# A change to a kernel

A Trainium2 kernel in Tile for eight cores. Each change is traced through the code before it is run; then its result is given, and at the end why.

## The inputs

From the reference program:

~~~python
D_MODEL = 1024
BATCH = 1
SEQ = 2048
DEPTH = 1
HEAD_DIM = 64
D_ATTN = D_MODEL // 2
D_RWKV = D_MODEL - D_ATTN
N_Q_HEADS = D_ATTN // HEAD_DIM
N_KV_HEADS = max(1, N_Q_HEADS // 4)
Q_PER_KV = N_Q_HEADS // N_KV_HEADS
D_KV = N_KV_HEADS * HEAD_DIM
WINDOW = 128
BLOCK = 128
N_BUCKETS = 32
MAX_DISTANCE = 128
N_RWKV_HEADS = D_RWKV // HEAD_DIM
LORA_DECAY = 64
LORA_ICLR = 64
LORA_GATE = 128
RWKV_COLS = 3 * D_RWKV + LORA_DECAY + LORA_ICLR + LORA_GATE
RWKV_SPLITS = (D_RWKV, 2 * D_RWKV, 3 * D_RWKV, 3 * D_RWKV + LORA_DECAY, 3 * D_RWKV + LORA_DECAY + LORA_ICLR)
D_IN = D_ATTN + 2 * D_KV + RWKV_COLS
D_FF = 4 * D_MODEL
CONV_WIDTH = 3
NORM_EPS = 1e-6
GN_EPS = 64e-5
NEG_INF = -1e30
kernel_name = "hymba_swa_sink_rwkv7_convffn_sandwich"
_drawn_inputs = setup_float32
def setup_float32(seed: int = 0) -> dict:
    key = jax.random.key(0)
    ks = jax.random.split(key, 24)
    L = DEPTH
    nrm = lambda k, shape, s: jax.random.normal(k, shape, jnp.float32) * s
    return {
        "x": jax.random.normal(ks[0], (BATCH, SEQ, D_MODEL), jnp.float32),
        "norm_mix_pre": 1.0 + nrm(ks[1], (L, D_MODEL), 0.02),
        "norm_mix_post": 1.0 + nrm(ks[2], (L, D_MODEL), 0.02),
        "norm_ffn_pre": 1.0 + nrm(ks[3], (L, D_MODEL), 0.02),
        "norm_ffn_post": 1.0 + nrm(ks[4], (L, D_MODEL), 0.02),
        "w_in": nrm(ks[5], (L, D_MODEL, D_IN), D_MODEL ** -0.5),
        "rel_bias": nrm(ks[6], (N_BUCKETS, N_Q_HEADS), 0.5),
        "sinks": nrm(ks[7], (L, N_Q_HEADS), 0.5),
        "rwkv_shift_mix": jax.random.uniform(ks[8], (L, RWKV_COLS), jnp.float32),
        "w0": jax.random.uniform(ks[9], (L, D_RWKV), jnp.float32, -5.0, 0.0),
        "w_decay_up": nrm(ks[10], (L, LORA_DECAY, D_RWKV), 0.5 * LORA_DECAY ** -0.5),
        "a0": nrm(ks[11], (L, D_RWKV), 0.1),
        "w_iclr_up": nrm(ks[12], (L, LORA_ICLR, D_RWKV), 0.5 * LORA_ICLR ** -0.5),
        "w_gate_up": nrm(ks[13], (L, LORA_GATE, D_RWKV), LORA_GATE ** -0.5),
        "k_k": 0.85 + nrm(ks[14], (L, D_RWKV), 0.05),
        "k_a": 1.0 + nrm(ks[15], (L, D_RWKV), 0.05),
        "r_k": nrm(ks[16], (L, N_RWKV_HEADS, HEAD_DIM), 0.1),
        "ln_x_g": 1.0 + nrm(ks[17], (L, D_RWKV), 0.02),
        "ln_x_b": nrm(ks[18], (L, D_RWKV), 0.02),
        "w_out": nrm(ks[19], (L, D_MODEL, D_MODEL), D_MODEL ** -0.5),
        "w_ffn_up": nrm(ks[20], (L, D_MODEL, 2 * D_FF), D_MODEL ** -0.5),
        "conv_w": nrm(ks[21], (L, CONV_WIDTH, 2 * D_FF), CONV_WIDTH ** -0.5),
        "conv_b": nrm(ks[22], (L, 2 * D_FF), 0.02),
        "w_ffn_down": nrm(ks[23], (L, D_FF, D_MODEL), D_FF ** -0.5),
    }
def setup_float32(seed=0):
    import zlib
    import numpy as np
    out = dict(_drawn_inputs(seed))
    spreads = {}
    factors = {'norm_mix_post': 3.38,
     'norm_ffn_pre': 3.603,
     'norm_ffn_post': 17.528,
     'sinks': 43.048,
     'ln_x_g': 3.685,
     'ln_x_b': 3.771,
     'conv_b': 3.479}
    for name, (base, spread) in spreads.items():
        noise = np.random.default_rng([zlib.crc32(name.encode()), seed]).standard_normal(out[name].shape)
        drawn = base * np.exp(spread * noise) if base else spread * noise
        out[name] = __import__('jax').numpy.asarray(drawn.astype(out[name].dtype))
    for name, factor in factors.items():
        out[name] = (out[name] * factor).astype(out[name].dtype)
    return out
def setup_inputs():
    return {k: jnp.asarray(v).astype(jnp.bfloat16) for k, v in setup_float32(0).items()}
~~~

## The kernel

This version passes the check below. Parts that the changes do not touch are left out, as marked.

~~~python
import numpy as np
import concourse.bass as bass
import concourse.tile as tile
from concourse import mybir
BF = mybir.dt.bfloat16
F32 = mybir.dt.float32
AF = mybir.ActivationFunctionType
ALU = mybir.AluOpType
AX = mybir.AxisListType
GROUP = [list(range(8))]
KAPPA = float(np.exp(-0.5))
NEG = -1e30
def input_shard_spec():
    return {}
def _constants():
    ident = np.eye(128, dtype=np.float32)
    bones = np.kron(np.eye(2), np.ones((64, 64))).astype(np.float32)
    center = ident - bones / 64.0
    i = np.arange(64)
    strict_u = np.tile((i[:, None] < i[None, :]).astype(np.float32), (2, 1))
    incl_u = np.tile((i[:, None] <= i[None, :]).astype(np.float32), (2, 1))
    strict_l = np.tile((i[:, None] > i[None, :]).astype(np.float32), (2, 1))
    eye2 = np.tile(np.eye(64, dtype=np.float32), (2, 1))
    return np.concatenate([ident, bones, bones / 64.0, center, strict_u, incl_u, -strict_l, eye2, -strict_u, -incl_u], axis=1)
# ... lines 25 to 38 left out
def kernel(tc, ins, outs):
# ... lines 40 to 50 left out
    scratch = nc.dram_tensor("bias_scratch", (128 * 3072 + 3072,), BF)
    pid = nc.partition_id()
    W = lambda n: ins[n][0]
    x_all = ins["x"][0]
    from contextlib import ExitStack
    with ExitStack() as top:
        P = top.enter_context
        per = P(tc.tile_pool(name="per", bufs=1))
        ring = P(tc.tile_pool(name="ring", bufs=2))
        psum = P(tc.tile_pool(name="psum", bufs=5, space=bass.MemoryType.PSUM))
        uid = [0]
        def T(pool, shape, dt, name):
            return pool.tile(shape, dt, name=name, tag=name)
# ... lines 64 to 66 left out
        def table(name):
            pl = nc.scalar.preload_act_table_set(name)
            for a in acts:
                tc.add_manual_dep(pl.ins, a.ins.name, order, reason="table set")
            acts.clear()
            loaded[0] = pl
        def act_fn(o_, i_, func, **kw):
            a = nc.scalar.activation(o_, i_, func, **kw)
            tc.add_manual_dep(a.ins, loaded[0].ins.name, order, reason="table set")
            acts.append(a)
        def PS(shape, dt=F32):
            uid[0] += 1
            return psum.tile(shape, dt, name="ps%d" % uid[0], tag="ps")
        def PA(shape, dt=F32):
            uid[0] += 1
            return psum.tile(shape, dt, name="pa%d" % uid[0], tag="pa", bufs=3)
# ... lines 83 to 88 left out
        ident = sl["ident"]
# ... lines 90 to 93 left out
        x2 = T(per, [128, 2, 1024], BF, "x2")
# ... lines 95 to 99 left out
        mx = mixctx.enter_context(tc.tile_pool(name="mx", bufs=1))
        mx2 = mixctx.enter_context(tc.tile_pool(name="mx2", bufs=2))
        s1ctx = ExitStack()
        s1 = s1ctx.enter_context(tc.tile_pool(name="s1", bufs=1))
        x_halo = s1.tile([128, 1024], BF, name="x_halo", tag="tC")
# ... lines 105 to 116 left out
        def load_row(eng, n):
            r0, k = rows[n]
            src = ins[n][0]
            if n == "r_k":
                src = src.rearrange("(a b) d -> a (b d)", b=2)
            else:
                src = src.rearrange("(n p) -> n p", p=128)
            eng.dma_start(prow[r0:r0 + k, :], src)
# ... lines 125 to 130 left out
        w_rv = ring.tile([128, 8, 512], BF, name="w_rv", tag="wu")
        w_att = T(mx, [128, 8, 768], BF, "w_att")
        w_in_src = W("w_in").rearrange("(k p) n -> p k n", p=128)
        def load_w(c0, c1):
            d0 = c0 if c0 < 1024 else c0 - 512
            nc.sync.dma_start(w_rw[:, :, d0:d0 + c1 - c0], w_in_src[:, :, 768 + c0:768 + c1])
# ... lines 137 to 175 left out
        def rsqrt_mean(pool, ss, scale, name, n=1):
            lg = pool.tile([128, n], F32, name=name + "l", tag="rsl", bufs=4)
            rs = pool.tile([128, n], F32, name=name + "r", tag="rsr", bufs=4)
            act_fn(lg[:], ss, AF.Ln, bias=epsn[:, 0:1], scale=scale)
            act_fn(rs[:], lg[:], AF.Exp, scale=-0.5)
            return rs
        MIX, W0, A0, KK, KA, RK, LG, LB, NM, NF = 0, 14, 18, 22, 26, 30, 34, 38, 42, 50
        hT = T(mx, [128, 8, 384], BF, "hT")
        def norm_t(src, dst, gain0, flag=None, after=None):
            junk = mx2.tile([128, 1024], BF, name="h", tag="h")
            ss = mx2.tile([128, 1], F32, name="ss", tag="ss")
            sq_ = nc.scalar.activation(junk[:], src, AF.Square, accum_out=ss[:])
            if after is not None:
                tc.add_manual_dep(sq_.ins, after.ins.name, order, reason="both row scales first")
            rs = rsqrt_mean(mx2, ss[:], 1.0 / 1024, "n")
            dg = mx2.tile([128, 128], BF, name="dg", tag="dg")
# ... lines 192 to 210 left out
        pp = PA([128, 64], BF)
        nc.tensor.transpose(pp[:, 0:58], prow[:], ident[0:58, 0:58])
        nc.vector.tensor_copy(par[:, 0:58], pp[:, 0:58])
        pcf = T(mx, [128, 2], F32, "pcf")
# ... lines 215 to 218 left out
        omm = T(mx, [128, 14], F32, "omm")
        nc.vector.tensor_scalar(omm[:], par[:, MIX:MIX + 14], -1.0, 1.0, ALU.mult, ALU.add)
        oka = T(s1, [128, 4], F32, "oka")
        nc.vector.tensor_scalar(oka[:], par[:, KA:KA + 4], -1.0, 1.0, ALU.mult, ALU.add)
        brk = T(mx, [128, 4, 128], BF, "brk")
        for p in range(4):
            nc.vector.tensor_scalar(brk[:, p], sl["bones"], par[:, RK + p:RK + p + 1], None, ALU.mult)
        table("sigmoid_and_others")
        def shift_mm(m):
            ps = (PA if 8 <= m < 11 else PS)([128, 257])
            w, c = (w_rv, m - 8) if 8 <= m < 12 else (w_rw, m if m < 8 else m - 4)
            for k in range(8):
                nc.tensor.matmul(ps[:], w[:, k, c * 128:(c + 1) * 128], hT[:, k, 127:384], start=(k == 0), stop=(k == 7))
            return ps
        def shift_scale(m, ps, eng=None):
            tmp = mx2.tile([128, 256], F32, name="shtmp", tag="shtmp")
            if eng is None:
                nc.scalar.activation(tmp[:], ps[:, 1:257], AF.Identity, scale=omm[:, m:m + 1])
            else:
                eng.tensor_scalar(tmp[:], ps[:, 1:257], omm[:, m:m + 1], None, ALU.mult)
            return tmp
        def shift_mix(m, ps, dst, eng=None, tmp=None):
            if tmp is None:
                tmp = shift_scale(m, ps, eng)
            nc.vector.scalar_tensor_tensor(dst, ps[:, 0:256], par[:, MIX + m:MIX + m + 1], tmp[:], ALU.mult, ALU.add)
        def shifted(m, dst):
            shift_mix(m, shift_mm(m), dst)
        def query_mm(j, ps=None, ks=range(8)):
            if ps is None:
                ps = PS([128, 256])
            for k in ks:
                nc.tensor.matmul(ps[:], w_att[:, k, j * 128:(j + 1) * 128], hT[:, k, 128:384], start=(k == 0), stop=(k == 7))
            return ps
        def query_out(j, ps):
            nc.scalar.activation(qz[0:64, j, 0, :], ps[0:64, :], AF.Identity, scale=0.125)
            nc.scalar.activation(qz[64:128, j, 1, :], ps[64:128, :], AF.Identity, scale=0.125)
        f2 = lambda t: t.rearrange("p a b -> p (a b)")
        v16 = lambda t: t[:].rearrange("p a (c b) -> p (a c) b", b=64)
        H = lambda hp: slice(hp * 64, hp * 64 + 64)
# ... lines 258 to 269 left out
        sqk = s1.tile([128, 4, 256], BF, name="sqk", tag="tB")
        rn = s1.tile([128, 4, 256], BF, name="rn", tag="tC")
        kp = T(s1, [128, 4, 256], BF, "kp")
        PP = T(s1, [128, 16, 65], BF, "PP")
        Pi = T(s1, [128, 16, 64], BF, "Pi")
        PT = T(mx, [128, 16], F32, "PT")
        nc.gpsimd.memset(PP[:, :, 0:1], 1.0)
        def keys(p):
            shifted(4 + p, kT[:, p])
            nc.vector.tensor_scalar(kkr[:, p], kT[:, p], par[:, KK + p:KK + p + 1], None, ALU.mult)
        def low_rank(p):
            ps = PS([128, 2, 256])
            nc.tensor.matmul(ps[:, 0], wdp[:, p * 128:(p + 1) * 128], L1[:], start=True, stop=True)
            nc.tensor.matmul(ps[:, 1], wap[:, p * 128:(p + 1) * 128], L1[:], start=True, stop=True)
            act_fn(thw[:, p], ps[:, 0], AF.Sigmoid, bias=par[:, W0 + p:W0 + p + 1])
            act_fn(tha[:, p], ps[:, 1], AF.Sigmoid, bias=par[:, A0 + p:A0 + p + 1])
        def decay(p):
            nc.vector.tensor_tensor_scan(cs[:, p * 256:(p + 1) * 256], f2(seg16[:])[:, 0:256], thw[:, p], 0.0, ALU.mult, ALU.add)
        def sq_keys(q):
            nc.vector.tensor_tensor(sqk[:, 2 * q:2 * q + 2], kkr[:, 2 * q:2 * q + 2], kkr[:, 2 * q:2 * q + 2], ALU.mult)
# ... lines 290 to 310 left out
        def key_norm(q):
            ps = PA([128, 512])
            nc.tensor.matmul(ps[:], sl["bones"], f2(sqk[:, 2 * q:2 * q + 2]), start=True, stop=True)
            lgt = T(s1, [128, 512], F32, "lgt%d" % q)
            nc.vector.tensor_scalar(lgt[:], ps[:], 1e-24, None, ALU.max)
            lgts.append(lgt)
        def key_rsqrt(q):
            act_fn(lgts[q][:], lgts[q][:], AF.Ln, scale=float(2.0 ** 20))
            act_fn(f2(rn[:, 2 * q:2 * q + 2]), lgts[q][:], AF.Exp, scale=-0.5, bias=epsn[:, 2:3])
        Bt = T(mx, [128, 16, 64], BF, "Bt")
        Kt = T(mx, [128, 16, 64], BF, "Kt")
        AR = T(mx, [128, 4, 2, 2, 128], BF, "AR")
# ... lines 323 to 342 left out
        nc.gpsimd.tensor_tensor(kp[:], tha[:], bc4(par[:, KA:KA + 4]), ALU.mult)
        nc.gpsimd.tensor_tensor(kp[:], kp[:], bc4(oka[:]), ALU.add)
        nc.gpsimd.tensor_tensor(kp[:], kp[:], kT[:], ALU.mult)
        nc.gpsimd.tensor_tensor(Kt[:], v16(kp), Pi[:], ALU.mult)
# ... lines 347 to 365 left out
        def bias_rows():
            ps = PA([8, 384])
            nc.tensor.matmul(ps[:], rb[:], oh[:], start=True, stop=True)
            nc.vector.tensor_tensor(brow[:], ps[:], ohn[:], ALU.add)
            nc.sync.dma_start(bass.AP(scratch, 0, [[384, 8], [3072, 128], [1, 384]]), brow[:].unsqueeze(1).broadcast_to([8, 128, 384]))
            nc.sync.dma_start(bias1[:], bass.AP(scratch, 127, [[3071, 128], [384, 8], [1, 256]]))
        def conv_params():
            cp_ = PA([128, 256], BF)
            for j in range(2):
                nc.tensor.transpose(cp_[:, j * 128:(j + 1) * 128], crow[:, j, :], ident)
            nc.vector.tensor_copy(cpar[:], cp_[:])
        XA = [T(mx, [128, 2, 4, 128], BF, "XA%d" % c) for c in range(2)]
# ... lines 378 to 384 left out
        def key_mm(g, ps, ks):
            for k in ks:
                nc.tensor.matmul(ps[:], wkd[:, k, g].rearrange("p a d -> p (a d)"), hT[:, k, :], start=(k == 0), stop=(k == 7))
        def key_out(g, ps):
            nc.scalar.copy(akT[:, g], ps[:])
        def value_proj(t):
            ps = PA([128, 128])
            for k in range(8):
                nc.tensor.matmul(ps[:], hT[:, k, t * 128:(t + 1) * 128], w_att[:, k, 640:768], start=(k == 0), stop=(k == 7))
            return lambda: nc.scalar.copy(avt[:, t].rearrange("p (g a d) -> p g a d", g=2, a=2), ps[:].rearrange("p (g d) -> p g d", g=2).unsqueeze(2).broadcast_to([128, 2, 2, 64]))
        soft, spsum, vtile = {}, {}, {}
        def score(b, j, pool):
            ps = pool([128, 2, 256])
            for g in range(2):
                nc.tensor.matmul(ps[:, g], qz[:, j, g, b * 128:(b + 1) * 128], akT[:, j // 2, b * 128:b * 128 + 256], start=True, stop=False)
                nc.tensor.matmul(ps[:, g], ident, bias1[:, j * 2 + g, :], start=False, stop=(b == 1))
                if b == 0:
                    nc.tensor.matmul(ps[:, g, 0:128], ident, pcn[:], start=False, stop=True)
            spsum[b, j] = ps
        def softmax(b, j):
            if j == 0:
                soft[b] = [T(s2, [128, 8, 256], BF, "Pm%d" % b)] + [T(s2, [128, 8], F32, "%s%d" % (n, b)) for n in ("mm", "nm", "sm", "sk")]
            Pm, mm, nm, sm, sk = soft[b]
            ps = spsum[b, j]
            h2_ = slice(j * 2, j * 2 + 2)
            nc.vector.tensor_reduce(mm[:, h2_], ps[:], AX.X, ALU.max)
            nc.vector.tensor_tensor(mm[:, h2_], mm[:, h2_], sinks[:, h2_], ALU.max)
            nc.vector.tensor_scalar(nm[:, h2_], mm[:, h2_], -1.0, None, ALU.mult)
            for g in range(2):
                i = j * 2 + g
                act_fn(Pm[:, i], ps[:, g], AF.Exp, bias=nm[:, i:i + 1], accum_out=sm[:, i:i + 1])
        def sinks_of(b):
            Pm, mm, nm, sm, sk = soft[b]
            nc.vector.tensor_tensor(sk[:], nm[:], sinks[:], ALU.add)
            act_fn(sk[:], sk[:], AF.Exp)
        def sums(b):
            Pm, mm, nm, sm, sk = soft[b]
            nc.vector.tensor_tensor(sm[:], sm[:], sk[:], ALU.add)
            nc.vector.reciprocal(sm[:], sm[:])
        def normalise(b):
            Pm, mm, nm, sm, sk = soft[b]
            nc.gpsimd.tensor_tensor(Pm[:, 5:8], Pm[:, 5:8], sm[:, 5:8].unsqueeze(2).broadcast_to([128, 3, 256]), ALU.mult)
            for i in range(5):
                nc.vector.tensor_scalar(Pm[:, i], Pm[:, i], sm[:, i:i + 1], None, ALU.mult)
        def turn(b, g):
            tp = PA([128, 2, 4, 128], BF)
            for kb in range(2):
                for j in range(4):
                    nc.tensor.transpose(tp[:, kb, j, :], soft[b][0][:, g * 4 + j, kb * 128:(kb + 1) * 128], ident)
            ptb = mx2.tile([128, 2, 512], BF, name="ptb", tag="ptb")
            (nc.vector.tensor_copy if g else nc.scalar.copy)(ptb[:], tp[:].rearrange("p a b c -> p a (b c)"))
            vtile[b, g] = ptb
        def values(b, g):
            ptb = vtile[b, g]
            ps = PA([128, 512])
            for kb in range(2):
                nc.tensor.matmul(ps[:], avt[:, b + kb, g * 128:(g + 1) * 128], ptb[:, kb], start=(kb == 0), stop=(kb == 1))
            for hp in range(2):
                (nc.vector.tensor_copy if g else nc.scalar.copy)(attnT[H(hp), 2 * g:2 * g + 2, b * 128:(b + 1) * 128], ps[H(hp), :].rearrange("p (j h q) -> p j h q", j=2, h=2)[:, :, hp])
        def warm(n):
            ps = PS([128, 512])
            for _ in range(n):
                nc.tensor.matmul(ps[:], ident, cst[:, 0:512], start=True, stop=True)
        def gate_rows():
            for q in range(2):
                ps = PA([128, 2, 256])
                for i in range(2):
                    p = q * 2 + i
                    nc.tensor.matmul(ps[:, i], wgp[:, p * 128:(p + 1) * 128], L2[:], start=True, stop=True)
                nc.scalar.copy(gate[:, q * 2:q * 2 + 2], ps[:])
            nc.gpsimd.tensor_tensor(vT[:], vT[:], gate[:], ALU.mult)
            nc.gpsimd.tensor_tensor(G1[:], gate[:], bc4(par[:, LG:LG + 4]), ALU.mult)
            nc.gpsimd.tensor_tensor(G2[:], gate[:], bc4(par[:, LB:LB + 4]), ALU.mult)
        def bonus(q):
            ps = PS([128, 512])
            for i in range(2):
                nc.tensor.matmul(ps[:, i * 256:(i + 1) * 256], brk[:, 2 * q + i], rk[:, 2 * q + i], start=True, stop=True)
            def out_part():
                bt = mx2.tile([128, 512], BF, name="bt", tag="ob")
                g2 = f2(G2[:, 2 * q:2 * q + 2])
                nc.vector.tensor_tensor(bt[:], ps[:], f2(vT[:, 2 * q:2 * q + 2]), ALU.mult)
                nc.vector.tensor_tensor(g2, g2, bt[:], ALU.add)
            return out_part
        def go(w, n=1):
            for _ in range(n):
                next(w, None)
        s1ctx.close()
        s2ctx = ExitStack()
        s2 = s2ctx.enter_context(tc.tile_pool(name="s2", bufs=1, reuse_waits="tile"))
        attnT = T(s2, [128, 4, 256], BF, "attnT")
        groups = [(cj, hp) for cj in range(2) for hp in range(2)]
        LQb, LQk, Ln_, WY = {}, {}, {}, {}
        nmask = sl["nmask"].unsqueeze(1).broadcast_to([128, 4, 128])
        mask2 = cst[:, 512:640].unsqueeze(1).broadcast_to([128, 4, 128])
        wo_a = T(s2, [128, 4, 1024], BF, "wo_a")
        wo_r = T(s2, [128, 4, 1024], BF, "wo_r")
        nc.sync.dma_start(wo_a[:], W("w_out")[0:512].rearrange("(j p) n -> p j n", p=128))
        nc.sync.dma_start(wo_r[:], W("w_out")[512:1024].rearrange("(j p) n -> p j n", p=128))
        e4 = sl["eye2"].unsqueeze(1).broadcast_to([128, 4, 64])
        cur = {}
        cs_ = lambda cp: slice(cp * 64, cp * 64 + 64)
        def chunk_systems(g):
            cj, hp = g
# ... lines 488 to 494 left out
            for p in range(4):
                for cp in range(2):
                    nc.tensor.matmul(bps[H(cp), p, :], Bt[H(hp), p * 4 + cj * 2 + cp, :], AR[H(hp), p, cj, :, cs_(cp)], start=True, stop=True)
            LQb[g] = T(s2, [128, 4, 128], BF, "LQb%d%d" % g)
            Ln_[g] = T(s2, [128, 4, 64], BF, "Ln%d%d" % g)
            nc.vector.tensor_tensor(Ln_[g][:], lps[:], sl["sl"].unsqueeze(1).broadcast_to([128, 4, 64]), ALU.mult)
            nc.vector.tensor_tensor(LQb[g][:], bps[:], nmask, ALU.mult)
        def key_systems(g):
            cj, hp = g
            kps = PS([128, 4, 128])
            for p in range(4):
                for cp in range(2):
                    nc.tensor.matmul(kps[H(cp), p, :], Kt[H(hp), p * 4 + cj * 2 + cp, :], AR[H(hp), p, cj, :, cs_(cp)], start=True, stop=True)
            LQk[g] = T(s2, [128, 4, 128], BF, "LQk%d%d" % g)
            nc.scalar.copy(LQk[g][:], kps[:])
            nc.gpsimd.tensor_tensor(LQk[g][:], LQk[g][:], mask2, ALU.mult)
        def inverse_start(g):
            pq = s2.tile([128, 2, 4, 64], BF, name="pq%d%d" % g, tag="pq%d%d" % g, bufs=2)
            nc.gpsimd.tensor_tensor(pq[:, 1], LQb[g][:, :, 0:64], e4, ALU.add)
            cur[g] = (Ln_[g], LQb[g][:, :, 0:64], None, pq)
        def square(g, it):
            pn, pt, both, nt = cur[g]
            pw = None
            if it < 5:
# ... lines 519 to 525 left out
                pw = s2.tile([128, 4, 64], BF, name="pw%d%d" % g, tag="pw%d%d" % g, bufs=2)
# ... lines 527 to 536 left out
            else:
                pq = s2.tile([128, 2, 4, 64], BF, name="pq%d%d" % g, tag="pq%d%d" % g, bufs=2)
            if it < 4:
                (nc.vector.tensor_copy if g[1] else nc.scalar.copy)(pq[:, 0], ps[:, :, 0])
            if it > 0:
                nc.vector.tensor_tensor(pq[:, 1], ps[:, :, 1], nt[:, 1], ALU.add)
            cur[g] = (pw, pq[:, 0], pq, pq)
        def token_major(src_of, dst, how):
            ps = PA([128, 4, 128], F32 if how == "center" else BF)
            for p in range(4):
                if how == "center":
                    nc.tensor.matmul(ps[:, p, :], src_of(p), sl["center"], start=True, stop=True)
                else:
                    nc.tensor.transpose(ps[:, p, :], src_of(p), ident)
            if how == "center":
                nc.scalar.copy(dst, ps[:])
            elif how == "negate":
                nc.vector.tensor_scalar(dst, ps[:], -1.0, None, ALU.mult)
            else:
                nc.vector.tensor_copy(dst, ps[:])
        ch = lambda t, cj: (lambda p: t[:, p * 4 + cj * 2:p * 4 + cj * 2 + 2, :].rearrange("q a b -> q (a b)"))
        def a_values(g):
            cj, hp = g
            ps = PS([128, 4, 64])
            for p in range(4):
                for cp in range(2):
                    s = H(cp)
                    nc.tensor.matmul(ps[s, p, :], LQk[g][s, p, 0:64], Vtk[s, cj, p, H(hp)], start=True, stop=True)
            nc.scalar.copy(XA[cj][:, hp, :, 64:128], ps[:])
        def weave_copies():
            for cj in range(2):
# ... lines 568 to 570 left out
                yield
                ps = PA([128, 4, 128], BF)
                for p in range(4):
                    nc.tensor.transpose(ps[:, p, :], AR[:, p, cj, 0], ident)
                nc.vector.tensor_copy(XA[cj][:, :, :, 0:64].rearrange("q h p k -> q p h k"), ps[:].rearrange("q p (h k) -> q p h k", h=2))
                yield
# ... lines 577 to 580 left out
        for i, g in enumerate(groups):
            chunk_systems(g)
            inverse_start(g)
            if i == 1:
                k0 = PS([128, 384])
                key_mm(0, k0, range(4))
            elif i == 2:
                key_mm(0, k0, range(4, 8))
                key_out(0, k0)
        for it in range(6):
# ... lines 591 to 598 left out
            if it == 0:
                q2 = PA([128, 256])
                query_mm(2, q2)
                for g in groups:
                    key_systems(g)
                q3 = PA([128, 256])
                query_mm(3, q3)
                bias_rows()
                query_out(2, q2)
                query_out(3, q3)
            elif it == 2:
                go(wcopy, 1)
            elif it == 4:
                value_proj(1)()
            elif it == 5:
                gate_rows()
                value_proj(2)()
        for g in groups:
            cj, hp = g
            ws = PS([128, 4, 128])
            for p in range(4):
                for cp in range(2):
                    s = H(cp)
                    nc.tensor.matmul(ws[s, p, :], cur[g][3][s, 1, p, :], XA[cj][s, hp, p, :], start=True, stop=True)
            WY[g] = T(s2, [128, 4, 128], BF, "WY%d%d" % g)
            if hp:
                nc.scalar.copy(WY[g][:], ws[:])
            else:
                nc.vector.tensor_copy(WY[g][:], ws[:])
        U, QT, EZs = {}, {}, {}
        Q2 = T(s2, [128, 4, 256], BF, "Q2")
        Oloc = T(s2, [128, 4, 256], F32, "Oloc")
        PTv = PT[:].rearrange("q (p c) -> q p c", p=4)
        ARc = lambda c: AR[:, :, c // 2, 1, (c % 2) * 64:(c % 2) * 64 + 64]
        scaled = lambda o_, i_, c, n: nc.vector.tensor_tensor(o_, i_, PTv[:, :, c:c + 1].broadcast_to([128, 4, n]), ALU.mult)
        def transition(c):
            cj, cp = c // 2, c % 2
            s = H(cp)
            ds = PS([128, 4, 128])
            for p in range(4):
                for hp in range(2):
                    g, h = (cj, hp), H(hp)
                    b_ = Btk[s, cj, p, h]
                    w_ = WY[g][s, p, 0:64]
                    nc.tensor.matmul(ds[h, p, 0:64], b_ if c == 0 else w_, w_ if c == 0 else b_, start=True, stop=False)
                    nc.tensor.matmul(ds[h, p, 0:64], sl["eye2"][s], sl["eye2"][s], start=False, stop=True)
                    nc.tensor.matmul(ds[h, p, 64:128], b_, WY[g][s, p, 64:128], start=True, stop=False)
                    nc.tensor.matmul(ds[h, p, 64:128], Ktk[s, cj, p, h], Vtk[s, cj, p, h], start=False, stop=True)
            if c == 0:
                EZs[1] = T(s2, [128, 4, 128], BF, "EZ1")
                scaled(EZs[1][:], ds[:], 0, 128)
            else:
                U[c] = T(s2, [128, 4, 128], BF, "U%d" % c)
                nc.scalar.copy(U[c][:], ds[:])
        def step(c):
            es = PS([128, 4, 128])
            for p in range(4):
                for hp in range(2):
                    h = H(hp)
                    nc.tensor.matmul(es[h, p, :], U[c][h, p, 0:64], EZs[c][h, p, :], start=True, stop=False)
                    nc.tensor.matmul(es[h, p, 64:128], ident[h, h], U[c][h, p, 64:128], start=False, stop=True)
            return es
        def unit_ops(c):
            cj, cp = c // 2, c % 2
            s = H(cp)
            qs, os_ = PS([128, 4, 64]), PS([128, 4, 64])
            for p in range(4):
                for hp in range(2):
                    g = (cj, hp)
                    h = H(hp)
                    Wm, Ym = WY[g][s, p, 0:64], WY[g][s, p, 64:128]
                    nc.tensor.matmul(qs[h, p, :], Wm, LQb[g][s, p, 64:128], start=True, stop=True)
                    nc.tensor.matmul(os_[h, p, :], Ym, LQb[g][s, p, 64:128], start=True, stop=False)
                    nc.tensor.matmul(os_[h, p, :], Vtk[s, cj, p, h], LQk[g][s, p, 64:128], start=False, stop=True)
            def out_part():
                if c == 0:
                    nc.vector.tensor_tensor(Q2[:, :, 0:64], qs[:], ARc(0), ALU.add)
                else:
                    QT[c] = T(s2, [128, 4, 64], BF, "QT%d" % c)
                    nc.vector.tensor_tensor(QT[c][:], qs[:], ARc(c), ALU.add)
                nc.scalar.copy(Oloc[:, :, c * 64:(c + 1) * 64], os_[:])
            return out_part
        def outputs(c):
            EZ = EZs[c]
            qs, os_ = PS([128, 4, 64]), PS([128, 4, 64])
            for p in range(4):
                for hp in range(2):
                    h = H(hp)
                    nc.tensor.matmul(qs[h, p, 0:64], EZ[h, p, 0:64], QT[c][h, p, :], start=True, stop=True)
                    nc.tensor.matmul(os_[h, p, :], EZ[h, p, 64:128], QT[c][h, p, :], start=True, stop=True)
            def out_part():
                nc.scalar.copy(Q2[:, :, c * 64:(c + 1) * 64], qs[:])
                ol = Oloc[:, :, c * 64:(c + 1) * 64]
                nc.vector.tensor_tensor(ol, os_[:], ol, ALU.add)
            return out_part
        send = T(s2, [128, 4, 128], BF, "send")
        transition(0)
        transition(1)
        transition(2)
        for c in range(1, 4):
            es = step(c)
            if c < 3:
                EZs[c + 1] = T(s2, [128, 4, 128], BF, "EZ%d" % (c + 1))
                scaled(EZs[c + 1][:], es[:], c, 128)
                if c == 1:
                    transition(3)
                    k1 = PA([128, 384])
                else:
                    key_mm(1, k1, range(2))
            else:
                ee = T(s2, [128, 4, 64], BF, "EE")
                scaled(ee[:], es[:, :, 0:64], c, 64)
                scaled(send[:, :, 64:128], es[:, :, 64:128], c, 64)
                key_mm(1, k1, range(2, 4))
                et = PS([128, 4, 64])
                for p in range(4):
                    for hp in range(2):
                        h = H(hp)
                        nc.tensor.matmul(et[h, p, :], ee[h, p, :], ident[h, h], start=True, stop=True)
                nc.vector.tensor_copy(send[:, :, 0:64], et[:])
        every = T(s2, [128, 8, 512], BF, "every")
        Zall = T(s2, [128, 8, 256], BF, "Zall")
        zv = Zall[:].rearrange("q r (p b) -> q r p b", p=4)
        nc.gpsimd.memset(Zall[:, 0], 0.0)
        with tc.collective(replica_groups=GROUP, shared_outs=[every[:]], sems=1) as cc:
            (recv,) = cc.sems
            inc = cc.remote_dma_broadcast_einops(every[:], send[:].rearrange("p a b -> p (a b)"), remote_sem=recv, repeat="R p f -> S p R f")
            score(1, 0, PA)
            key_mm(1, k1, range(4, 8))
            key_out(1, k1)
            score(1, 1, PA)
            unit_ops(1)()
            softmax(1, 0)
            unit_ops(2)()
            softmax(1, 1)
            later = unit_ops(3)
            cc.wait_inc(recv, inc, acquire=[every[:]])
        ev = every[:].rearrange("q r (p b) -> q r p b", p=4)
        nc.vector.tensor_copy(zv[:, 1], ev[:, 0, :, 64:128])
        for j in range(1, 7):
            zs = PS([128, 4, 64])
            for p in range(4):
                for hp in range(2):
                    h = H(hp)
                    nc.tensor.matmul(zs[h, p, :], ev[h, j, p, 0:64], zv[h, j, p, :], start=True, stop=True)
            nc.vector.tensor_tensor(zv[:, j + 1], zs[:], ev[:, j, :, 64:128], ALU.add)
            later()
            if j < 4:
                later = outputs(j)
            elif j < 6:
                later = bonus(j - 4)
            else:
                score(1, 2, PA)
        Z0 = T(s2, [128, 4, 64], BF, "Z0")
        nc.vector.tensor_copy(Z0[:].rearrange("p a b -> p (a b)"), Zall[:, bass.ds(pid, 1), :].rearrange("p a b -> p (a b)"))
        unit0 = unit_ops(0)
        softmax(1, 2)
        unit0()
        rwT = T(s2, [128, 4, 256], BF, "rwT")
        gn = []
        for q in range(2):
            ps = PS([128, 2, 256])
            for i in range(2):
                p = q * 2 + i
                for hp in range(2):
                    h = H(hp)
                    nc.tensor.matmul(ps[h, i, :], Z0[h, p, :], Q2[h, p, :], start=True, stop=True)
            ob = mx2.tile([128, 512], BF, name="ob", tag="ob")
            nc.vector.tensor_tensor(ob[:], ps[:].rearrange("p a b -> p (a b)"), f2(Oloc[:, 2 * q:2 * q + 2]), ALU.add)
            gn.append(ob)
        score(1, 3, PA)
        vss = []
        for q in range(2):
            sqo = mx2.tile([128, 512], BF, name="sqo", tag="sqo")
            nc.scalar.activation(sqo[:], gn[q][:], AF.Square)
            vs = PS([128, 512])
            nc.tensor.matmul(vs[:], sl["bmean"], sqo[:], start=True, stop=True)
            vss.append(vs)
        score(0, 0, PS)
        score(0, 1, PS)
        mos = {t: [None, None] for t in range(2)}
        def half_out(t, lhs, w, first):
            for hf in range(2):
                if first:
                    mos[t][hf] = PS([128, 512])
                for j in range(4):
                    nc.tensor.matmul(mos[t][hf][:], lhs[:, j, t * 128:(t + 1) * 128], w[:, j, hf * 512:(hf + 1) * 512], start=(first and j == 0), stop=(not first and j == 3))
        rgs = []
        for q in range(2):
            lg = mx2.tile([128, 512], F32, name="lgg", tag="lgg")
            act_fn(lg[:], vss[q][:], AF.Ln, bias=epsn[:, 1:2])
            rg = mx2.tile([128, 512], BF, name="rg", tag="rg")
            act_fn(rg[:], lg[:], AF.Exp, scale=-0.5)
            nc.vector.tensor_tensor(gn[q][:], gn[q][:], f2(G1[:, 2 * q:2 * q + 2]), ALU.mult)
            rgs.append(rg)
        softmax(1, 3)
        for q in range(2):
            nc.vector.tensor_tensor(rgs[q][:], rgs[q][:], gn[q][:], ALU.mult)
            nc.vector.tensor_tensor(f2(rwT[:, 2 * q:2 * q + 2]), rgs[q][:], f2(G2[:, 2 * q:2 * q + 2]), ALU.add)
        sinks_of(1)
        score(0, 2, PS)
        sums(1)
        normalise(1)
        softmax(0, 0)
        half_out(1, rwT, wo_r, True)
        score(0, 3, PA)
        softmax(0, 1)
        turn(1, 0)
        turn(1, 1)
        softmax(0, 2)
        half_out(0, rwT, wo_r, True)
        softmax(0, 3)
        sinks_of(0)
        values(1, 0)
        values(1, 1)
        sums(0)
        normalise(0)
        value_proj(0)()
        conv_params()
        def split_squares(parts, out_name, then=None):
            ssp = mx2.tile([128, 2], F32, name="ssp", tag="ssp", bufs=4)
            b0 = mx2.tile([128, 1], F32, name="b0", tag="sst", bufs=4)
            for hf, src in enumerate(parts):
                sqm = mx2.tile([128, 512], BF, name="sqm", tag="sqo")
                nc.scalar.activation(sqm[:], src, AF.Square, accum_out=ssp[:, hf:hf + 1])
                if hf == 0:
                    nc.vector.tensor_scalar(b0[:], ssp[:, 0:1], 1.0 / 1024, 1e-6, ALU.mult, ALU.add)
                if then is not None:
                    then(hf)
            return ssp, b0, out_name
        def row_scale(parts):
            ssp, b0, out_name = parts
            lg = mx2.tile([128, 1], F32, name=out_name + "l", tag="rsl", bufs=4)
            rs = mx2.tile([128, 1], F32, name=out_name + "r", tag="rsr", bufs=4)
            act_fn(lg[:], ssp[:, 1:2], AF.Ln, bias=b0[:], scale=1.0 / 1024)
            act_fn(rs[:], lg[:], AF.Exp, scale=-0.5)
            return rs
        halves = (slice(0, 512), slice(512, 1024))
        mgs = {}
        def gained(t):
            def f(hf):
                mgs[t, hf] = mx2.tile([128, 512], BF, name="xt", tag=("rg" if hf else "ob"))
                nc.vector.tensor_tensor(mgs[t, hf][:], mos[t][hf][:], gpost[:, halves[hf]], ALU.mult)
            return f
        def residual(t, rs, hf):
            f = halves[hf]
            nc.vector.scalar_tensor_tensor(x2[:, t, f], mgs[t, hf][:], rs[:], x_own[:, t, f], ALU.mult, ALU.add)
        half_out(1, attnT, wo_a, False)
        turn(0, 0)
        turn(0, 1)
        p1 = split_squares([m[:] for m in mos[1]], "m1", gained(1))
        m1 = row_scale(p1)
        values(0, 0)
        values(0, 1)
# ... lines 853 to 855 left out
        wus = W("w_ffn_up").rearrange("(k p) n -> p k n", p=128)
        wu = []
        def up_chunk(i, pool, n):
            w = pool.tile([128, 8, 2, 256], BF, name="wu%d" % i, tag="wu", bufs=n)
            for gv in range(2):
                nc.sync.dma_start(w[:, :, gv, :], wus[:, :, gv * 4096 + i * 256:gv * 4096 + (i + 1) * 256])
            wu.append(w)
        for i in range(2):
            up_chunk(i, ring, 2)
        def up_mm(ps, f, gv, c0, c1):
            for k in range(8):
                nc.tensor.matmul(ps[:, c0:c1], wu[f // 2][:, k, gv, (f % 2) * 128:(f % 2) * 128 + 128], hT2[:, k, c0:c1], start=(k == 0), stop=(k == 7))
        ups = {}
        def spread(t, dg):
            for q in range(2):
                tp = PA([128, 4, 128])
                for k in range(4):
                    nc.tensor.matmul(tp[:, k, :], x2[:, t, (q * 4 + k) * 128:(q * 4 + k + 1) * 128], dg[:], start=True, stop=True)
                g = par[:, NF + q * 4:NF + q * 4 + 4].unsqueeze(2)
                nc.vector.tensor_tensor(hT2[:, q * 4:q * 4 + 4, 2 + t * 128:130 + t * 128], tp[:], g.broadcast_to([128, 4, 128]), ALU.mult)
        def first_half(i):
            ups[i] = (PA if i == 5 else PS)([128, 258])
            up_mm(ups[i], i // 2, i % 2, 130, 258)
        dgs = {t: mx2.tile([128, 128], BF, name="dg", tag="dg") for t in (1, 0)}
        n1 = row_scale(split_squares([x2[:, 1, f] for f in halves], "n1"))
        nc.vector.tensor_scalar(dgs[1][:], ident, n1[:], None, ALU.mult)
        p0 = split_squares([m[:] for m in mos[0]], "m0", gained(0))
        m0 = row_scale(p0)
        warm(5)
        residual(0, m0, 0)
        residual(0, m0, 1)
        p0 = split_squares([x2[:, 0, f] for f in halves], "n0")
        spread(1, dgs[1])
        n0 = row_scale(p0)
        halo = T(s2, [128, 8, 2], BF, "halo")
        nc.vector.tensor_copy(halo[:], hT2[:, :, 256:258])
        hall = T(s2, [128, 8, 16], BF, "hall")
        ccx = ExitStack()
        cc = ccx.enter_context(tc.collective(replica_groups=GROUP, shared_outs=[hall[:]], sems=1))
        (recv,) = cc.sems
        inc = cc.remote_dma_broadcast_einops(hall[:], f2(halo[:]), remote_sem=recv, repeat="R p f -> S p R f")
        nc.vector.tensor_scalar(dgs[0][:], ident, n0[:], None, ALU.mult)
        warm(4)
        for i in range(2):
            first_half(i)
        spread(0, dgs[0])
        for i in range(2, 6):
            first_half(i)
        table("gelu_apprx_tanh_and_others")
        cc.wait_inc(recv, inc, acquire=[hall[:]])
        ccx.close()
        nc.vector.tensor_scalar(hT2[:, :, 0:2], hall[:, bass.ds((pid + 7) % 8, 1), :].rearrange("p a (k c) -> p (a k) c", c=2), pcf[:, 0:1], None, ALU.mult)
        byhand.close()
        s2ctx.close()
        mixctx.close()
        ff = P(tc.tile_pool(name="ff", bufs=1))
        ff2 = P(tc.tile_pool(name="ff2", bufs=2))
        for i in range(2, 16):
            up_chunk(i, ff, 3)
        wds = W("w_ffn_down").rearrange("(c f p) n -> c p f n", p=128, f=4)
        wd = []
        for i in range(8):
            w = T(ff, [128, 4, 1024], BF, "wd%d" % i)
            nc.sync.dma_start(w[:], wds[i])
            wd.append(w)
        act = T(ff, [128, 32, 256], BF, "act")
        for f in range(32):
            ys = []
            for gv in range(2):
                m = gv * 32 + f
                if 2 * f + gv in ups:
# ... lines 927 to 931 left out
                y = ff2.tile([128, 256], F32, name="y%d" % gv, tag="y%d" % gv, bufs=3)
                nc.scalar.activation(y[:], ps[:, 2:258], AF.Identity, scale=cpar[:, 128 + m:129 + m], bias=cpar[:, 192 + m:193 + m])
                nc.vector.scalar_tensor_tensor(y[:], ps[:, 1:257], cpar[:, 64 + m:65 + m], y[:], ALU.mult, ALU.add)
                yb = ff2.tile([128, 256], F32 if gv == 0 else BF, name="yb%d" % gv, tag="yb%d" % gv, bufs=3)
                nc.vector.scalar_tensor_tensor(yb[:], ps[:, 0:256], cpar[:, m:m + 1], y[:], ALU.mult, ALU.add)
                ys.append(yb)
            ga = ff2.tile([128, 256], BF, name="ga", tag="ga", bufs=3)
# ... lines 939 to 941 left out
        for t in range(2):
            fo = [PS([128, 512]) for _ in range(2)]
            ssp = ff2.tile([128, 2], F32, name="fssp", tag="fssp")
            mg = T(ff, [128, 1024], BF, "mg%d" % t)
            for hf in range(2):
                fs = slice(hf * 512, (hf + 1) * 512)
                for f in range(32):
                    nc.tensor.matmul(fo[hf][:], act[:, f, t * 128:(t + 1) * 128], wd[f // 4][:, f % 4, fs], start=(f == 0), stop=(f == 31))
                sqm = ff2.tile([128, 512], BF, name="fsq", tag="fsq")
                nc.scalar.activation(sqm[:], fo[hf][:], AF.Square, accum_out=ssp[:, hf:hf + 1])
                if hf == 0:
                    b0 = ff2.tile([128, 1], F32, name="fb0", tag="fb0")
                    nc.vector.tensor_scalar(b0[:], ssp[:, 0:1], 1.0 / 1024, 1e-6, ALU.mult, ALU.add)
                nc.vector.tensor_tensor(mg[:, fs], fo[hf][:], gpost2[:, fs], ALU.mult)
            lg = ff2.tile([128, 1], F32, name="flg", tag="flg")
            rs = ff2.tile([128, 1], F32, name="frs", tag="frs")
            act_fn(lg[:], ssp[:, 1:2], AF.Ln, bias=b0[:], scale=1.0 / 1024)
            act_fn(rs[:], lg[:], AF.Exp, scale=-0.5)
            ob = [T(ff, [128, 256], BF, "outb%d%d" % (t, i)) for i in range(4)]
            rv = [T(ff, [128, 8, 256], BF, "rv%d%d" % (t, i)) for i in range(4)]
            ov = out[0].rearrange("(r t p) f -> t p r f", t=2, p=128)[t]
            for i in range(4):
                fs = slice(i * 256, (i + 1) * 256)
                nc.vector.scalar_tensor_tensor(ob[i][:], mg[:, fs], rs[:], x2[:, t, fs], ALU.mult, ALU.add)
            with tc.collective(replica_groups=GROUP, shared_outs=[r[:] for r in rv], sems=4) as cc:
                incs = [cc.remote_dma_broadcast_einops(rv[i][:], ob[i][:], remote_sem=cc.sems[i], repeat="R p f -> S p R f") for i in range(4)]
                for i in range(4):
                    cc.wait_inc(cc.sems[i], incs[i], acquire=[rv[i][:]])
                    nc.sync.dma_start(ov[:, :, i * 256:(i + 1) * 256], rv[i][:])
~~~

## The check

Each version is built for the chip and then run in the instruction-level simulator with its race detector on. The run must end, and the outputs must be finite and agree with the reference within bounds. A version can fail by a data race, a semaphore race, a deadlock, NaN or inf, wrong values, a read of memory that it has not written, or a refusal by the build. The simulator fills memory that was never written with NaN and refuses most reads of bytes that still belong to an earlier tile. Tile gives a tile its slot at its first write; tiles of one tag take their slots in the order in which the code first writes them, while other ready work may be reordered; a deadlock over slots is found when the kernel is built. The race detector takes semaphore waits and drains, with what follows from them, as order. Queue order serves between TensorE's matmuls and transposes, except in the row-tile case below; on another engine it does not order a compute instruction's write after an earlier compute instruction's read, whatever the distance. It also counts as data races, when nothing orders them, two engines on one PSUM bank and 32-partition quadrant, reads included; two matmuls from different row tiles of one tiling mode into one bank and quadrant; and two Pool instructions in which different Q7 cores both read or both write the same 16 partitions, the cores being counted from each operand's start partition. A wait on an engine's compute instruction covers its earlier compute instructions. Most reads of SBUF or PSUM bytes last written under another tensor's name are refused, padding included.

## Change 1, to the kernel above

~~~diff
--- before.py
+++ after.py
@@ -460,7 +460,7 @@
             for i in range(2):
                 nc.tensor.matmul(ps[:, i * 256:(i + 1) * 256], brk[:, 2 * q + i], rk[:, 2 * q + i], start=True, stop=True)
             def out_part():
-                bt = mx2.tile([128, 512], BF, name="bt", tag="ob")
+                bt = mx2.tile([128, 512], BF, name="bt", tag="bt")
                 g2 = f2(G2[:, 2 * q:2 * q + 2])
                 nc.vector.tensor_tensor(bt[:], ps[:], f2(vT[:, 2 * q:2 * q + 2]), ALU.mult)
                 nc.vector.tensor_tensor(g2, g2, bt[:], ALU.add)
@@ -726,11 +726,12 @@
             score(1, 0, PA)
             key_mm(1, k1, range(4, 8))
             key_out(1, k1)
+            softmax(1, 0)
             score(1, 1, PA)
-            unit_ops(1)()
-            softmax(1, 0)
+            u1 = unit_ops(1)
+            softmax(1, 1)
+            u1()
             unit_ops(2)()
-            softmax(1, 1)
             later = unit_ops(3)
             cc.wait_inc(recv, inc, acquire=[every[:]])
         ev = every[:].rearrange("q r (p b) -> q r p b", p=4)
@@ -742,18 +743,18 @@
                     h = H(hp)
                     nc.tensor.matmul(zs[h, p, :], ev[h, j, p, 0:64], zv[h, j, p, :], start=True, stop=True)
             nc.vector.tensor_tensor(zv[:, j + 1], zs[:], ev[:, j, :, 64:128], ALU.add)
+            if j == 6:
+                Z0 = T(s2, [128, 4, 64], BF, "Z0")
+                nc.vector.tensor_copy(Z0[:].rearrange("p a b -> p (a b)"), Zall[:, bass.ds(pid, 1), :].rearrange("p a b -> p (a b)"))
             later()
             if j < 4:
                 later = outputs(j)
+            elif j < 5:
+                later = unit_ops(0)
             elif j < 6:
-                later = bonus(j - 4)
+                later = bonus(0)
             else:
-                score(1, 2, PA)
-        Z0 = T(s2, [128, 4, 64], BF, "Z0")
-        nc.vector.tensor_copy(Z0[:].rearrange("p a b -> p (a b)"), Zall[:, bass.ds(pid, 1), :].rearrange("p a b -> p (a b)"))
-        unit0 = unit_ops(0)
-        softmax(1, 2)
-        unit0()
+                later = bonus(1)
         rwT = T(s2, [128, 4, 256], BF, "rwT")
         gn = []
         for q in range(2):
@@ -766,7 +767,8 @@
             ob = mx2.tile([128, 512], BF, name="ob", tag="ob")
             nc.vector.tensor_tensor(ob[:], ps[:].rearrange("p a b -> p (a b)"), f2(Oloc[:, 2 * q:2 * q + 2]), ALU.add)
             gn.append(ob)
-        score(1, 3, PA)
+        score(1, 2, PA)
+        later()
         vss = []
         for q in range(2):
             sqo = mx2.tile([128, 512], BF, name="sqo", tag="sqo")
@@ -774,6 +776,7 @@
             vs = PS([128, 512])
             nc.tensor.matmul(vs[:], sl["bmean"], sqo[:], start=True, stop=True)
             vss.append(vs)
+        score(1, 3, PA)
         score(0, 0, PS)
         score(0, 1, PS)
         mos = {t: [None, None] for t in range(2)}
@@ -791,11 +794,12 @@
             act_fn(rg[:], lg[:], AF.Exp, scale=-0.5)
             nc.vector.tensor_tensor(gn[q][:], gn[q][:], f2(G1[:, 2 * q:2 * q + 2]), ALU.mult)
             rgs.append(rg)
+        softmax(1, 2)
         softmax(1, 3)
+        sinks_of(1)
         for q in range(2):
             nc.vector.tensor_tensor(rgs[q][:], rgs[q][:], gn[q][:], ALU.mult)
             nc.vector.tensor_tensor(f2(rwT[:, 2 * q:2 * q + 2]), rgs[q][:], f2(G2[:, 2 * q:2 * q + 2]), ALU.add)
-        sinks_of(1)
         score(0, 2, PS)
         sums(1)
         normalise(1)
@@ -815,17 +819,21 @@
         normalise(0)
         value_proj(0)()
         conv_params()
-        def split_squares(parts, out_name, then=None):
-            ssp = mx2.tile([128, 2], F32, name="ssp", tag="ssp", bufs=4)
-            b0 = mx2.tile([128, 1], F32, name="b0", tag="sst", bufs=4)
+        def sq_half(name, st, hf, src, then=None):
+            if st is None:
+                st = (mx2.tile([128, 2], F32, name="ssp", tag="ssp", bufs=4), mx2.tile([128, 1], F32, name="b0", tag="sst", bufs=4), name)
+            sqm = mx2.tile([128, 512], BF, name="sqm", tag="sqo")
+            nc.scalar.activation(sqm[:], src, AF.Square, accum_out=st[0][:, hf:hf + 1])
+            if hf == 0:
+                nc.vector.tensor_scalar(st[1][:], st[0][:, 0:1], 1.0 / 1024, 1e-6, ALU.mult, ALU.add)
+            if then is not None:
+                then(hf)
+            return st
+        def split_squares(parts, name, then=None):
+            st = None
             for hf, src in enumerate(parts):
-                sqm = mx2.tile([128, 512], BF, name="sqm", tag="sqo")
-                nc.scalar.activation(sqm[:], src, AF.Square, accum_out=ssp[:, hf:hf + 1])
-                if hf == 0:
-                    nc.vector.tensor_scalar(b0[:], ssp[:, 0:1], 1.0 / 1024, 1e-6, ALU.mult, ALU.add)
-                if then is not None:
-                    then(hf)
-            return ssp, b0, out_name
+                st = sq_half(name, st, hf, src, then)
+            return st
         def row_scale(parts):
             ssp, b0, out_name = parts
             lg = mx2.tile([128, 1], F32, name=out_name + "l", tag="rsl", bufs=4)
@@ -877,16 +885,21 @@
             ups[i] = (PA if i == 5 else PS)([128, 258])
             up_mm(ups[i], i // 2, i % 2, 130, 258)
         dgs = {t: mx2.tile([128, 128], BF, name="dg", tag="dg") for t in (1, 0)}
-        n1 = row_scale(split_squares([x2[:, 1, f] for f in halves], "n1"))
+        g0 = gained(0)
+        s1_ = sq_half("n1", None, 0, x2[:, 1, halves[0]])
+        s0_ = sq_half("m0", None, 0, mos[0][0][:], g0)
+        sq_half("n1", s1_, 1, x2[:, 1, halves[1]])
+        n1 = row_scale(s1_)
         nc.vector.tensor_scalar(dgs[1][:], ident, n1[:], None, ALU.mult)
-        p0 = split_squares([m[:] for m in mos[0]], "m0", gained(0))
-        m0 = row_scale(p0)
+        sq_half("m0", s0_, 1, mos[0][1][:], g0)
+        m0 = row_scale(s0_)
         warm(5)
         residual(0, m0, 0)
         residual(0, m0, 1)
         p0 = split_squares([x2[:, 0, f] for f in halves], "n0")
         spread(1, dgs[1])
         n0 = row_scale(p0)
+        nc.vector.tensor_scalar(dgs[0][:], ident, n0[:], None, ALU.mult)
         halo = T(s2, [128, 8, 2], BF, "halo")
         nc.vector.tensor_copy(halo[:], hT2[:, :, 256:258])
         hall = T(s2, [128, 8, 16], BF, "hall")
@@ -894,12 +907,9 @@
         cc = ccx.enter_context(tc.collective(replica_groups=GROUP, shared_outs=[hall[:]], sems=1))
         (recv,) = cc.sems
         inc = cc.remote_dma_broadcast_einops(hall[:], f2(halo[:]), remote_sem=recv, repeat="R p f -> S p R f")
-        nc.vector.tensor_scalar(dgs[0][:], ident, n0[:], None, ALU.mult)
         warm(4)
-        for i in range(2):
-            first_half(i)
         spread(0, dgs[0])
-        for i in range(2, 6):
+        for i in range(5):
             first_half(i)
         table("gelu_apprx_tanh_and_others")
         cc.wait_inc(recv, inc, acquire=[hall[:]])
~~~

### Trace

1. The hunks, in the diff's order.
 - `bonus`: `bt` moves from tag "ob" to a new tag "bt" in `mx2` (bufs=2, 1 KiB per partition each).
 - First collective: `softmax(1, 0)` before `score(1, 1, PA)`; `unit_ops(1)` split into `u1` and `u1()` around `softmax(1, 1)`. Tags "ps", "pa"; tiles `soft[1]`, `QT[1]`, `Oloc`.
 - Chain loop: `Z0` at j == 6, `unit_ops(0)` at j == 4, `bonus(0)` at 5, `bonus(1)` at 6; `score(1, 2, PA)` leaves the loop.
 - After the `ob` loop: `score(1, 2, PA)` and `later()`.
 - `score(1, 3, PA)` after the `vss` loop.
 - `softmax(1, 2)` and `sinks_of(1)` around `softmax(1, 3)`.
 - `split_squares` rebuilt on `sq_half`; tags "ssp", "sst", "sqo".
 - n1 and m0 halves interleaved; tags "ob", "rg", "rsl", "rsr".
 - `dgs[0]` written before the second collective; `spread(0, dgs[0])` before the `first_half` calls, which become five.

2. Tag "ob". With the new order `bonus(1)`'s out_part runs after `gn.append(ob)` ran twice. Would `bt` need a slot that `gn[0]` or `gn[1]` still holds? Under "ob" it would, since the two slots are held until `nc.vector.tensor_tensor(rgs[q][:], rgs[q][:], gn[q][:], ALU.mult)`. Under "bt" the two slots serve `bonus(0)` and `bonus(1)` alone. "ob" now holds gn[0], gn[1], mgs[1,0], mgs[0,0]. The third is written by `gained(1)` after the `rgs` products, so gn[0] has its last reader earlier. Growth is 2 KiB per partition; the total cannot be formed with allocations left out.

3. First collective. "pa" has 3 slots: k1, s10, s11. `key_out(1, k1)` frees k1 and `softmax(1, 0)` frees s10. `softmax(1, 0)` still creates `soft[1]` by `if j == 0`, ahead of `softmax(1, 1)`. score(1, 1) reads `akT[:, 0]`, written by `key_out(0, k0)`. On "ps": unit_ops(1) takes two, `u1()` reads both, unit_ops(2) takes two and is drained, unit_ops(3) takes two. Does unit_ops(3) have to wait for a reader coming later in the code? At most six tiles are in play, and the two oldest are read by `u1()`, which stands before `unit_ops(2)()`. The readers of u1 sit behind `softmax(1, 1)` on VectorE and ScalarE, which waits only for `score(1, 1, PA)`, earlier on TensorE. No cycle.

4. Chain loop by hand. On entry `later` is unit 3's out_part, holding two "ps".
 - j=1: zs makes three; `later()` writes QT[3]; outputs(1) takes two, reading EZs[1] and QT[1] (written by `u1()`).
 - j=2: later() is outputs(1)'s part; outputs(2) follows, with QT[2] written in the collective.
 - j=3: outputs(3) reads QT[3], written at j=1.
 - j=4: later() ends outputs(3); `later = unit_ops(0)`.
 - j=5: later() writes `Q2[:, :, 0:64]` and `Oloc` columns 0:64; `later = bonus(0)`.
 - j=6: Z0, then bonus(0)'s part, then `later = bonus(1)`.
 Every out_part runs once, and no trip has more than five live "ps" tiles: two held, one zs, and two new ones after the held pair's readers are in the code.

5. Does Z0 read all of Zall too early? The copy stands after `zv[:, j + 1]` of j=6, that is `zv[:, 7]`; slots 1 to 7 are written, and slot 0 by `nc.gpsimd.memset(Zall[:, 0], 0.0)`. The registered slice covers any pid from 0 to 7. Z0 is made once, before its matmul use.

6. Does the `ob` loop read complete operands? Q2's four column blocks come from unit 0 (j=5) and outputs 1 to 3 (j=2, 3, 4); Oloc's blocks come from units 0 to 3, with outputs 1 to 3 adding to theirs. All precede. G2's second half gets bonus(1) at `later()` after the loop; its reader is `f2(G2[:, 2 * q:2 * q + 2])` in the rwT add, further down. The moved `later()` therefore keeps the value.

7. Ring "ps" after the chain: bonus1, q0, q1, vs0, vs1, s00, s01, s02, mos[1] two. s00 needs a sixth slot: bonus1 is read at `later()` before the `vss` loop, and q0 and q1 by the `ob` adds. s00, s01 and s02 take these three places. mos[1] needs two more: vs0 and vs1 are freed by the Ln lines, ahead of `half_out(1, rwT, wo_r, True)`. TensorE waits only on earlier work. Ring "pa": s12 and s13 are live together, with the third slot empty; `score(0, 3, PA)` and `turn(1, 0)` come after `softmax(1, 3)`.

8. `sinks_of(1)` reads `nm` over all eight heads. `softmax(1, 2)` and `softmax(1, 3)` now both stand above it, and 0 and 1 ran in the collective. `sums(1)` remains later than sk's Exp. Closed by `softmax(1, 3)` preceding `sinks_of(1)`.

9. `sq_half`. The first call builds `st` with ssp, b0 and the name; `return st` hands it on, and `row_scale` unpacks three fields. Column 0 is written at hf=0, column 1 at hf=1, and b0 at hf=0 from column 0. Row scale for n1 follows `sq_half("n1", s1_, 1, ...)`, for m0 follows `sq_half("m0", s0_, 1, ...)`. First-write order of ssp: m1, n1, m0, n0, four tiles on `bufs=4`. "rsl" and "rsr" keep the order m1, n1, m0, n0. `g0 = gained(0)` binds t=0, and `then(hf)` makes mgs[0,0] and mgs[0,1], both before `residual(0, m0, ...)`. "sqo" tiles have no reader after the Square, so two slots rotate.

10. Can Square and the gained multiply meet on mos[0]'s bank? The Trainium skill's PSUM page says ScalarE and VectorE reads of one bank and quadrant collide. Both name the same tile, and Tile serialises same-bank pairs of two engines within a tensor; interleaving n1 between them removes no such edge. The lines completing mos[0] and x2 for t=1 lie in 853 to 855, left out and untouched.

11. `dgs[0]` now precedes halo on VectorE. It waits for n0, which needs `residual(0, ...)`, earlier on VectorE; n0 does not depend on halo or the collective. dg slots: dgs[1] is still first-written before dgs[0].

12. Five ups. `first_half(0)` to `(4)` take PS, five slots of five. mos[0] was read by `g0` and the Squares, and warm's tile has no reader, so all five can be reached. spread(0) uses PA and writes hT2 columns 2:130, while first_half reads 130:258. Then `if 2 * f + gv in ups` fails for key 5 (f=2, gv=1), and that block takes the general branch as keys 6 to 63 do; its text is left out. By then ups[0] and ups[1] have been evacuated by f=0, and wu[1] remains in `ring`, so both weights and a slot exist whichever tag is used. hT2 columns 0:2 are written after `cc.wait_inc` and before the FFN loop.

13. Bits in the ups banks: the later 0:130 group's start clears has_written of the bank but not data, as the PSUM page states; the 130:258 group was already complete. Nothing here depends on the number of ups.

14. Forecast: no deadlock, stale read or lost value follows from the printed lines. The riskiest new access is bonus(1)'s `bt` written while both `ob` tiles are held, and `tag="bt"` closes it. What remains open is the 2 KiB of growth and the unseen general FFN branch. A pass is expected.

Verdict before the run: it passes the check (chance of passing: 86 in 100).

### Result

The version passed the check.

## Why change 1 passed

A near version deadlocked:

~~~text
concourse.bass_interp.DeadlockException: Deadlock detected!
Tile bt_1938 (needed by I-1939, InstTensorTensor from kernel.py::465) is waiting for a slot of tag 'ob' of pool 'mx2' (bufs=2); all of that tag's slots are held by ob_1924, ob_1931.
If the tiles on a line above must be live at the same time, raise bufs= for their tag or give some of them another tag.
Core 0, ins I-1940, InstTensorTensor from kernel.py::466 deadlocked waiting for instruction I-1939, InstTensorTensor from kernel.py::465 to complete in instruction I-1940
[cut]
~~~

From that version to this one:

~~~diff
--- before.py
+++ after.py
@@ -461,5 +461,5 @@
                 nc.tensor.matmul(ps[:, i * 256:(i + 1) * 256], brk[:, 2 * q + i], rk[:, 2 * q + i], start=True, stop=True)
             def out_part():
-                bt = mx2.tile([128, 512], BF, name="bt", tag="ob")
+                bt = mx2.tile([128, 512], BF, name="bt", tag="bt")
                 g2 = f2(G2[:, 2 * q:2 * q + 2])
                 nc.vector.tensor_tensor(bt[:], ps[:], f2(vT[:, 2 * q:2 * q + 2]), ALU.mult)
~~~

The change moves `later()` for `bonus(1)` below the loop that makes the two `ob` tiles. There `gn[0]` and `gn[1]` hold both slots of tag "ob" in `mx2` (`bufs=2`), and their last readers, `nc.vector.tensor_tensor(rgs[q][:], rgs[q][:], gn[q][:], ALU.mult)`, stand further down. `out_part` first writes `bt` at `nc.vector.tensor_tensor(bt[:], ps[:], f2(vT[:, 2 * q:2 * q + 2]), ALU.mult)`.

Under tag "ob" that write needs a third slot. Its release depends on the `rgs` products, which wait in turn on the `vss` chain and stand after the blocked write on VectorE. The near version differs only in that tag, and its message names it: `bt_1938` waits for tag 'ob', "held by ob_1924, ob_1931"; I-1940, the add into G2, waits on I-1939.

`tag="bt"` gives the two bonus tiles two slots of their own, so neither waits on `gn`. In the kernel before the change `bonus(1)`'s `later()` ran at j=6, before either `ob` was written, so sharing was safe there. The slot rule, that a tag's tiles share `bufs` slots and a tile takes one at first write, comes from the stated check and the message; it decides here together with the order that the kernel fixes on VectorE (`byhand`), in which the `rgs` products stand after the blocked write.

On a chip. No chip run of this version is shown, and a pass in the simulator leaves that open.

The trace in hindsight. Step 2 decided it: it asked whether `bt` needs a slot still held by `gn`, and closed it by the new tag; the message confirms this exactly. Step 12 holds as far as the code is printed: "Five ups" and "key 5 (f=2, gv=1)" are right, and `if 2 * f + gv in ups` does fail for key 5; what the general branch then does rests on lines left out, as the step admits. Step 13's claim about a later 0:130 group also rests on those lines. Step 9's remark that "sqo" tiles have no reader after the Square is true of the `sqm` tiles that `sq_half` makes, but too broad for the tag: the two `sqo` tiles of the `vss` loop are read by `nc.tensor.matmul(vs[:], sl["bmean"], sqo[:], start=True, stop=True)`, which stands earlier in the code, so the slots still come free. Step 7's "TensorE waits only on earlier work" is asserted after a slot count that holds on recount: the tenth tile from bonus1 reuses vs1's slot. The result settles the doubts of step 14, the 2 KiB of growth and the unseen general FFN branch.

To carry over. When a deferred write is moved past the first writes of other tiles of its tag, count the slots those tiles hold until their last reader, and check whether that reader stands behind the moved write.
